# A change to a kernel

A Trainium2 kernel in Tile. Each change is traced through the code before it is run; then its result is given, and at the end why.

## The inputs

From the reference program:

~~~python
D_MODEL = 2048
BATCH = 1
SEQ = 512
DEPTH = 1
CHUNK = 64
PLE_DIM = 256
EPS = 1e-6
A_HEADS = 8
A_HEAD_DIM = 128
A_WIDTH = A_HEADS * A_HEAD_DIM
IDX_HEADS = 16
IDX_DIM = 64
TOPK_MAX = 256
R_HEADS = 8
R_KEY_DIM = 128
R_VAL_DIM = 128
R_WIDTH = R_HEADS * R_VAL_DIM
ROPE_BASE = 10000.0
N_BUCKETS = 32
MAX_DISTANCE = 128
SPLITS = (A_WIDTH, A_WIDTH, A_WIDTH, A_WIDTH,
          IDX_HEADS * IDX_DIM, IDX_DIM, IDX_HEADS,
          R_HEADS * R_KEY_DIM, R_HEADS * R_KEY_DIM,
          R_WIDTH, R_WIDTH,
          D_MODEL, D_MODEL)
IN_WIDTH = int(sum(SPLITS))
SPLIT_POINTS = tuple(int(s) for s in np.cumsum(SPLITS)[:-1])
kernel_name = 'hybrid_dsa_retention_gated_block'
_drawn_inputs = setup_inputs
def setup_inputs(seed: int = 0) -> dict:
    key = jax.random.key(seed)
    ks = jax.random.split(key, 14)
    f32 = jnp.float32
    x = jax.random.normal(ks[0], (BATCH, SEQ, D_MODEL), f32)
    p = jax.random.normal(ks[1], (DEPTH, BATCH, SEQ, PLE_DIM), f32)
    offsets = jax.random.randint(ks[2], (BATCH, 1), 0, 64) * CHUNK
    positions = (offsets + jnp.arange(SEQ)[None, :]).astype(jnp.int32)
    w_in = jax.random.normal(ks[3], (DEPTH, D_MODEL, IN_WIDTH), f32) * D_MODEL ** -0.5
    norm_gain = 1.0 + 0.02 * jax.random.normal(ks[4], (DEPTH, D_MODEL), f32)
    w_a_out = jax.random.normal(ks[5], (DEPTH, A_WIDTH, D_MODEL), f32) * A_WIDTH ** -0.5
    w_b_out = jax.random.normal(ks[6], (DEPTH, R_WIDTH, D_MODEL), f32) * R_WIDTH ** -0.5
    w_o = jax.random.normal(ks[7], (DEPTH, D_MODEL, D_MODEL), f32) * D_MODEL ** -0.5
    ret_gn_gain = 1.0 + 0.02 * jax.random.normal(ks[8], (DEPTH, R_WIDTH), f32)
    w_ple = jax.random.normal(ks[9], (DEPTH, PLE_DIM, D_MODEL), f32) * PLE_DIM ** -0.5
    w_ple_gate = jax.random.normal(ks[10], (DEPTH, D_MODEL, D_MODEL), f32) * D_MODEL ** -0.5
    rel_bias = 0.5 * jax.random.normal(ks[11], (N_BUCKETS, A_HEADS), f32)
    final_gain = 1.0 + 0.02 * jax.random.normal(ks[12], (D_MODEL,), f32)
    return {'x': x, 'p': p, 'positions': positions, 'w_in': w_in, 'norm_gain': norm_gain,
            'w_a_out': w_a_out, 'w_b_out': w_b_out, 'w_o': w_o, 'ret_gn_gain': ret_gn_gain,
            'w_ple': w_ple, 'w_ple_gate': w_ple_gate, 'rel_bias': rel_bias,
            'final_gain': final_gain}
def setup_inputs(seed=0):
    import zlib
    import numpy as np
    out = dict(_drawn_inputs(seed))
    spreads = {}
    factors = {'norm_gain': 4.383, 'ret_gn_gain': 8.0, 'rel_bias': 3.247, 'final_gain': 2.908}
    for name, (base, spread) in spreads.items():
        noise = np.random.default_rng([zlib.crc32(name.encode()), seed]).standard_normal(out[name].shape)
        drawn = base * np.exp(spread * noise) if base else spread * noise
        out[name] = __import__('jax').numpy.asarray(drawn.astype(out[name].dtype))
    for name, factor in factors.items():
        out[name] = (out[name] * factor).astype(out[name].dtype)
    return out
~~~

## The kernel

This version passes the check below. Parts that the changes do not touch are left out, as marked.

~~~python
import collections
import contextlib
import heapq
import math
import concourse.bass as bass
import concourse.tile as tile
from concourse import mybir
F32 = mybir.dt.float32
F32R = mybir.dt.float32r
BF = mybir.dt.bfloat16
F16 = mybir.dt.float16
I32 = mybir.dt.int32
AF = mybir.ActivationFunctionType
OP = mybir.AluOpType
L = 512
D = 2048
KT = D // 128
NH = 8
NT = L // 128
EPS = 1e-6
NEG = -1e30
TOFF = [0, 128, 384, 768]
# ... lines 23 to 30 left out
def block_kernel(tc, xT, pT, posb, posq, w_in, w_v, w_r0, w_r1, w_ik, w_a, w_b, w_o, w_ple, w_gate,
                 w_gt, w_pt, fgb, tab, gains, cst, dec, out, out_a, out_b):
    nc = tc.nc
    pe, dve, act, pool, sp = nc.tensor, nc.vector, nc.scalar, nc.gpsimd, nc.sync
    with contextlib.ExitStack() as ctx:
        cp = ctx.enter_context(tc.tile_pool(name="consts", bufs=1))
        up = ctx.enter_context(tc.tile_pool(name="slots", bufs=U_BUFS))
        bp = ctx.enter_context(tc.tile_pool(name="big", bufs=BIG_BUFS))
        wp = ctx.enter_context(tc.tile_pool(name="weights", bufs=W_BUFS))
        sm = ctx.enter_context(tc.tile_pool(name="small", bufs=8))
        pp = ctx.enter_context(tc.tile_pool(name="psum", bufs=8, space=bass.MemoryType.PSUM))
        dp = ctx.enter_context(tc.tile_pool(name="dram", bufs=1, space=bass.MemoryType.DRAM))
        if MANUAL:
            ctx.enter_context(tc.manual_schedule())
        def U(name, dt=F32):
            return up.tile([128, L], dt, name=name, tag="u")
# ... lines 47 to 52 left out
        def tok(t):
            return slice(128 * t, 128 * t + 128)
# ... lines 55 to 61 left out
        def raw(src, k0, nk, cols, plus=None):
            raws.append((src, k0, nk, cols, plus))
            return len(raws) - 1
        def block(src, chunks, cols=128):
            ids, k0 = [], 0
            for nk in chunks:
                ids.append(len(units))
                units.append((raw(src, k0, nk, cols), None, nk, cols))
# ... lines 70 to 79 left out
        def block_wide_pair(s1, s2):
# ... lines 81 to 86 left out
            for r, plus in ((t, (s1, 0)), (w11, None), (w21, None), (w22, None), (t, (s1, 8)), (t, None), (s, None)):
                units.extend((r[n], plus and (plus[0], plus[1] + k), 2, 512) for n, k in enumerate(ks))
# ... lines 89 to 91 left out
        def add_block(r, b):
            src, k0 = b
            _, _, nk, cols, _ = raws[r]
            pool.dma_start(out=view(raw_tiles[r], nk, cols), in_=src[:, k0:k0 + nk, :], accum_op=OP.add)
        def load_to(n):
            need = max((u[0] for u in units[:n]), default=-1) + 1
            while state["raw"] < need:
                i = state["raw"]
                src, k0, nk, cols, plus = raws[i]
                if nk * cols <= L and i < 4:
                    t = U("wraw4").rearrange("p (a c) -> p a c", c=128)
                elif i in in_big:
                    t = B("wt").rearrange("p (a c) -> p a c", c=128)
                else:
                    t = wp.tile([128, 8, 128], F32, name="wraw", tag="wraw", bufs=RAW_BUFS)
                sp.dma_start(view(t, nk, cols), src[:, k0:k0 + nk, :])
# ... lines 108 to 111 left out
        def split_to(n, lag=1):
            while state["split"] < min(n, len(units)):
# ... lines 114 to 122 left out
                elif nk * cols == L and i > u_ik[-1]:
# ... lines 124 to 130 left out
                def rest(r=r, plus=plus, l=l, raw=raw, h=h):
# ... lines 132 to 136 left out
                    elif plus is not None:
# ... lines 138 to 145 left out
        waiting = collections.deque()
        soon = []
        tick = [0, 0]
        def later(n, f):
            if n <= 0:
                return f()
            tick[1] += 1
            heapq.heappush(soon, (tick[0] + n, tick[1], f))
        def step():
# ... lines 155 to 160 left out
            elif bg and not waiting and (tick[0] % state["rate"] == 0 or state["owed"]):
# ... lines 162 to 207 left out
        RUNS = [(n, part) for part, ns in enumerate(((0, 1), (0, 1), (2, 3), (2, 3, 4), (4, 5), (5, 6), (6,)))
# ... lines 209 to 212 left out
        def gemm_pair(ids, X, done, late=False, turned=False):
            p, v, q, r = (P("ps_" + n) for n in ("p", "v", "q", "r"))
            E = {}
            def copy(n, src):
                E[n] = U(n)
                act.activation(E[n], src, AF.Copy)
# ... lines 219 to 255 left out
            for at, (n, part, ks) in enumerate(runs):
                at = max(at - 4, 0) if late else at
                i, o = ids[n], banks[n]
                if at in SPLIT_AT and not (late and at == 2):
                    split_to(ids[0] + SPLIT_AT[at], 5 if at == 2 else 1)
                if at in LOAD_AT:
                    load_to(ids[LOAD_AT.index(at)] + AHEAD + LOADS)
                if waiting and state["banks"] and 4 <= at <= 9:
# ... lines 264 to 266 left out
                for k in ks:
# ... lines 268 to 270 left out
                    for j, (co, src) in enumerate(moving):
                        pe.matmul(o[:, co], w[:, k], src, start=(n < 4 and begin and k == 0 and j == 0),
# ... lines 273 to 278 left out
        def combos(lo, hi, name, keep=None):
            X = {n: [None] * 8 for n in PRODUCTS}
            T = {}
            def parts(n, k, src, sign=1.0):
                t = U(name + n, F32R)
                act.activation(t[:, LO], src, AF.Copy, scale=sign)
                if sign > 0:
                    dve.tensor_sub(t[:, HI], src, t[:, LO].bitcast(F32))
                else:
                    dve.scalar_tensor_tensor(t[:, HI], src, sign, t[:, LO].bitcast(F32), op0=OP.mult, op1=OP.subtract)
                dst = keep and keep(n, k)
                if dst is None:
                    X[n][k] = t
                else:
                    later(6, lambda: sp.dma_start(dst, t.bitcast(F32)))
# ... lines 294 to 300 left out
            def one(k, i):
# ... lines 302 to 304 left out
                elif i == 1:
                    sums(k)
                    parts("s3", k, T[k][1][:, LO])
                elif i == 2:
# ... lines 309 to 315 left out
        def residual_sums(raw, parts):
            X = {n: [None] * 8 for n in PRODUCTS}
            T = {}
            def high(n, k, src, sign):
                t = X[n][k] = U("r" + n, F32R)
                act.activation(t[:, LO], src, AF.Copy, scale=sign)
            def low(n, k, src, sign):
                t = X[n][k]
                if sign > 0:
                    dve.tensor_sub(t[:, HI], src, t[:, LO].bitcast(F32))
                else:
                    dve.scalar_tensor_tensor(t[:, HI], src, sign, t[:, LO].bitcast(F32), op0=OP.mult, op1=OP.subtract)
# ... lines 328 to 372 left out
        for k in range(KT):
            if k in (1, 2, 3, 4, 5, 7, 9, 11, 13, 15):
                load_to(state["raw"] + 1)
            if k < 10:
                t = U("xk")
                sp.dma_start(t, xT[:, k, :])
                xs.append(t)
            elif k % 2 == 0:
                t = B("xk2")
                sp.dma_start(t[:, 0:1024].rearrange("p (a c) -> p a c", a=2), xT[:, k:k + 2, :])
# ... lines 383 to 396 left out
        def rms_acc(src, k, c=ALL):
            sq = U("sq")
            act.activation(sq[:, c], src, AF.Square)
# ... lines 400 to 411 left out
        def x_split(k):
            h = U("hh", F32R)
            l = U("hl", F32R)
            act.activation(h, xs[k], AF.Copy, scale=ng[:, k:k + 1])
            dve.scalar_tensor_tensor(l, xs[k], ng[:, k:k + 1], h.bitcast(F32), op0=OP.mult, op1=OP.subtract)
            hparts.append((h, l))
        def rstd_nat(name, ts=range(NT)):
            ps = P("ps_ms")
            for t in ts:
                pe.matmul(ps[:, t:t + 1], acc[0][:, tok(t)], ones[:, 0:1], start=True, stop=True)
            r = cp.tile([128, NT], F32, name=name)
# ... lines 423 to 426 left out
        def bcast(r, name, ts=range(NT)):
            ps = P("ps_bc")
            n = slice(ts[0], ts[-1] + 1)
            rh, rl = (sm.tile([128, NT], F32R, name=v, tag=v, bufs=1) for v in ("rh", "rl"))
            dve.tensor_copy(rh[:, n], r[:, n])
            dve.tensor_sub(rl[:, n], r[:, n], rh[:, n].bitcast(F32))
            for t in ts:
                for i, v in enumerate((rh, rl)):
                    pe.matmul(ps[:, tok(t)], v[:, t:t + 1].to_broadcast([128, 128]), identr, start=(i == 0), stop=(i == 1))
# ... lines 436 to 445 left out
        sp.dma_start(cs, cst)
        sp.dma_start(pos_i, posb)
        sp.dma_start(posq_i, posq)
        sp.dma_start(tb, tab)
# ... lines 450 to 467 left out
        R = {}
# ... lines 469 to 471 left out
        later(12, lambda i=ix[2]: i.extend(iq_split(ps_iqs[2])))
        def f_sum():
            dve.tensor_add(acc[0], acc[0], acc[1])
        def f_rnat():
            R["nat"] = rstd_nat("r_nat")
            acc[0] = acc[1] = None
            r2w = cp.tile([128, NT], F32, name="r2w")
# ... lines 479 to 481 left out
        wq = cp.tile([128, NT, 16], F32, name="wq")
        def f_keys1():
            ps = P("ps_kn")
            for t in range(NT):
                pe.transpose(ps[:, tok(t)], kraw[:, tok(t)], ident)
            kn = U("kn")
            kst = S("kst", 24)
            kmv = S("kmv", 8)
            for t in range(NT):
                c = slice(128 * t, 128 * t + 64)
                dve.tensor_scalar(kn[:, c], ps[:, c], R["nat"][:, t:t + 1], None, op0=OP.mult)
                dve.tensor_scalar(wq[:, t, :], ps[:, 128 * t + 64:128 * t + 80], R["r2w"][:, t:t + 1], None,
                                  op0=OP.mult)
                dve.bn_stats(kst[:, 6 * t:6 * t + 6], kn[:, c])
# ... lines 496 to 499 left out
            pool.tensor_tensor(krs, krs, mhalf[:, 0:NT], op=OP.pow)
            R["k"] = kn, kmv, krs
        def f_keys2():
            kn, kmv, krs = R["k"]
            kd = U("kd")
            for t in range(NT):
                c = slice(128 * t, 128 * t + 64)
                for s in range(2):
                    dve.tensor_scalar(kd[:, 128 * t + 64 * s:128 * t + 64 * s + 64], kn[:, c],
                                      kmv[:, 2 * t:2 * t + 1], krs[:, t:t + 1], op0=OP.subtract, op1=OP.mult)
            R["kd"] = kd
        def f_values():
            v = U("rvx")
            for t in range(NT):
                act.activation(v[:, 48 * t:48 * t + 48], R["pkn"][:, 128 * t + 80:128 * t + 128], AF.Copy,
                               scale=R["nat"][:, t:t + 1])
            n = 0
            for i in range(2):
                src = v[:, 0:192].rearrange("p (t c) -> p t c", c=48)[:, :, n:n + L - RV[i]]
                dst = rd[i, :, :, RV[i]:].rearrange("t p c -> p t c")
                later(6, lambda dst=dst, src=src: sp.dma_start(dst, src))
                n += L - RV[i]
        def f_keys3():
            ps = P("ps_kT")
            for t in range(NT):
                pe.transpose(ps[:, tok(t)], R["kd"][:, tok(t)], ident)
# ... lines 526 to 579 left out
        def f_rope2():
# ... lines 581 to 585 left out
            act.activation(ct, ang, AF.Sin, scale=-1.0, bias=halfpi)
            dve.tensor_scalar(st[0:64, :], st[0:64, :], -1.0, None, op0=OP.mult)
            R["ct"], R["st"] = ct, st
        rd = dp.tile([2, NT, 128, L], F32, name="rd")
# ... lines 590 to 599 left out
        def index_score(n, lhsT, t):
# ... lines 601 to 603 left out
            q = lhsT[:, tok(t)]
# ... lines 605 to 615 left out
        def index_tile(m, ix):
            if m > 1:
                todo.extend(N3)
            for s in range(2):
                for t in range(1, NT):
# ... lines 621 to 623 left out
        x_at = {nk: hd[i] for i, nk in enumerate(x_away)}
        xn = {}
        def xn_load(k):
            for i in (k, k + 8):
                xn[i] = U("xn")
                sp.dma_start(xn[i], xT[:, i, :])
# ... lines 630 to 642 left out
        def f_masks():
            for t in range(1, NT):
# ... lines 645 to 672 left out
            q = 4 * gs[i // 4] + i % 4
            act.activation(bias_e[b][i // per][:, ln * (i % per):ln * (i % per + 1)], relf[:, :ln], AF.Sign,
                           bias=thr[:, q:q + 1])
        def bias_mm(b):
            t, gs = b
            ln = 128 * (t + 1)
            mk = bias_e.pop(b)
            per = 1024 // ln
            ps = P("ps_bias")
            for n in range(len(gs)):
                for i in range(2):
                    for j in range(4):
                        m = 4 * n + j
                        pe.matmul(ps[32 * j:32 * j + 32, ln * n:ln * n + ln], d2[:, i, :], mk[m // per][:, ln * (m % per):ln * (m % per + 1)],
                                  start=(i == 0), stop=(i == 1), tile_position=(0, 32 * j))
            return ps
        def bias_out(b, ps):
            t, gs = b
            ln = 128 * (t + 1)
            e = U("bev")
            act.activation(e[:, :ln * len(gs)], ps[:, :ln * len(gs)], AF.Copy, scale=d_back)
            for n, g in enumerate(gs):
                dst = bass.AP(tensor=scr.tensor, offset=scr.offset + 16 * (g % 8) * 1280 + TOFF[t],
                              ap=[[1280, 16], [128 * 1280, NH], [1, ln]])
                later(14 + 4 * n, lambda dst=dst, n=n: pool.dma_start(out=dst, in_=e[:, ln * n:ln * n + ln]))
        def bias_banks(banks):
            for b, ps in [(b, bias_mm(b)) for b in banks]:
                bias_out(b, ps)
        rounds = [lambda r=r, t=t: topk_round(t, r == 15) for r in range(16) for t in range(1, NT)]
        bg.append(lambda: xn_load(0))
        for k in range(8):
            bg.extend(x_steps(k))
        bg.extend([lambda: None] * 3)
        bg.extend(rounds)
        bg.append(lambda: state.update(rate=BG_RATES[3]))
        banks = [(t, tuple(range(8 * t + g, 8 * t + g + n))) for t, n in reversed(tuple(enumerate((4, 2, 1, 1))))
                 for g in range(0, 8, n)]
        for n in range(0, len(banks), 4):
            run = banks[n:n + 4]
            bg.extend([lambda b=b, i=i, j=j: bias_mask(b, i, j > 1) for j, b in enumerate(run)
                       for i in range(4 * len(b[1]))])
            bg.append(lambda run=run: waiting.append(run))
        def split(src, name, lag=0, gain=None):
            h = U(name + "h", F32R)
            l = U(name + "l", F32R)
            def low():
                if gain is None:
                    dve.tensor_sub(l, src, h.bitcast(F32))
                else:
                    dve.scalar_tensor_tensor(l, src, gain, h.bitcast(F32), op0=OP.mult, op1=OP.subtract)
            later(lag, lambda: act.activation(h, src, AF.Copy, scale=1.0 if gain is None else gain))
            later(lag and lag + 1, low)
            return h, l
        def three(o, lhs, rhs, cl, cr):
            pe.matmul(o, lhs[0][:, cl], rhs[0][:, cr], start=True, stop=False)
            pe.matmul(o, lhs[0][:, cl], rhs[1][:, cr], start=False, stop=False)
            pe.matmul(o, lhs[1][:, cl], rhs[0][:, cr], start=False, stop=True)
        def values(ids, n, each=lambda s: None):
            pss = [P("ps_vn") for _ in range(NT)]
            seq = ksteps(ids)
            for s, (i, k) in enumerate(seq):
                if k == 0:
                    split_to(i + AHEAD)
                    load_to(i + AHEAD + LOADS)
                h, l = loaded[i]
                a, b = hparts[s]
                for t in range(NT):
                    o = pss[t][:, 0:n]
                    pe.matmul(o, a[:, tok(t)], h[:, k], start=(s == 0), stop=False)
                    pe.matmul(o, a[:, tok(t)], l[:, k], start=False, stop=False)
                    pe.matmul(o, b[:, tok(t)], h[:, k], start=False, stop=(s == KT - 1))
                    step()
                each(s)
            return pss
        def normal(ps, t, n):
            v = U("rv")
            act.activation(v[:, 0:n], ps[:, 0:n], AF.Copy, scale=R["nat"][:, t:t + 1])
            return v[:, 0:n]
        yd, bd, zd, qd, kd = (dp.tile([NH, 128, L], F32, name=n) for n in ("yd", "bd", "zd", "qd", "kd"))
        vd = dp.tile([2, 7, 128, L], F32, name="vd")
        krd = dp.tile([NH, 128, 384], F32, name="krd")
        def retention(h):
            hc = slice(128 * (h % 4), 128 * (h % 4) + 128)
            g128 = (1.0 - 2.0 ** (-5.0 - h)) ** 128
            dect, rv = U("dect"), U("rvh")
            later(24, lambda: sp.dma_start(dect[:, 0:257], dec[:, h, :]))
            later(32, lambda: sp.dma_start(rv.rearrange("p (t c) -> p t c", t=NT),
                                           rd[h // 4, :, :, hc].rearrange("t p c -> p t c")))
            ct, st = R["ct"], R["st"]
            E = {}
            def rotate(i, o):
                E[i] = o
                b = U("rb")
                act.activation(b[0:64, :], o[64:128, :], AF.Copy)
                act.activation(b[64:128, :], o[0:64, :], AF.Copy)
                later(3, lambda: dve.tensor_mul(o, o, ct))
                later(5, lambda: dve.tensor_mul(b, b, st))
                later(7, lambda: dve.tensor_add(o, o, b))
                if i:
                    for n, f in steps:
                        later(n, f)
            def queries():
                E["qt"] = U("qt")
                dve.tensor_mul(E["qt"][:, 0:384].rearrange("p (t q) -> p t q", t=3),
                               E[0][:, 128:].rearrange("p (t q) -> p t q", t=3),
                               dect[:, None, 128:256].to_broadcast([128, 3, 128]))
            def scores():
                ps = E["ps"] = P("ps_rs")
                for t in range(NT):
                    pe.matmul(ps[:, tok(t)], E[1][:, tok(t)], E[0][:, tok(t)], start=True, stop=True)
            def decay():
                at = E["at"] = U("at")
                dve.tensor_mul(at.rearrange("p (t q) -> p t q", t=NT), E["ps"].rearrange("p (t q) -> p t q", t=NT),
                               dect[:, None, 0:128].to_broadcast([128, NT, 128]))
            def turn(src, n, name):
                b = U(name)
                w = 32 * n
                dve.transpose(out=b[:, 0:4 * w].rearrange("p (j t c) -> p t j c", j=4, t=n),
                              in_=src[:, 0:4 * w].rearrange("p (t j c) -> p t j c", t=n, j=4))
                return b[:, 0:4 * w]
            def send(b, dst):
                w = b.shape[1] // 4
                for i in range(4):
                    sp.dma_start(dst.rearrange("(j r) (i x) -> i r j x", j=4, i=4)[i],
                                 b[32 * i:32 * i + 32, :].rearrange("r (j x) -> r j x", j=4))
            def keys(i):
                if i == 0:
                    E["kb"] = turn(E[1], 3, "kb")
                elif i == 1:
                    send(E["kb"], krd[h])
                elif i == 2:
                    E["kr"] = U("kr")
                    sp.dma_start(E["kr"][:, 0:384], krd[h])
                else:
                    E["kn"] = U("kn")
                    act.activation(E["kn"][:, 0:384].rearrange("p (t i c) -> p i t c", t=3, i=4),
                                   E["kr"][:, 0:384].rearrange("p (i t c) -> p i t c", i=4, t=3),
                                   AF.Copy, scale=dect[:, 256:257])
            def states(i):
                if i == 0:
                    ps = E["ps"] = P("ps_kv")
                    for t in range(3):
                        pe.matmul(ps[:, tok(t)], E["kn"][:, tok(t)], rv[:, tok(t)], start=True, stop=True)
                elif i == 1:
                    E["s"] = U("state")
                    act.activation(E["s"][:, 0:128], E["ps"][:, 0:128], AF.Copy)
                else:
                    for t in (1, 2):
                        dve.scalar_tensor_tensor(E["s"][:, tok(t)], E["s"][:, tok(t - 1)], g128, E["ps"][:, tok(t)],
                                                 op0=OP.mult, op1=OP.add)
            def values_out(t):
                if t == 0:
                    E["py"] = P("ps_y")
                    E["st"] = S("gst", 24)
                    E["mv"] = S("gmv", 8)
                o = E["py"][:, tok(t)]
                pe.matmul(o, E["at"][:, tok(t)], rv[:, tok(t)], start=True, stop=(t == 0))
                if t:
                    pe.matmul(o, E["qt"][:, tok(t - 1)], E["s"][:, tok(t - 1)], start=False, stop=True)
            def norm():
                st, mv, py = E["st"], E["mv"], E["py"]
                for t in range(NT):
                    dve.bn_stats(st[:, 6 * t:6 * t + 6], py[:, tok(t)])
                for t in range(NT):
                    dve.bn_aggr(mv[:, 2 * t:2 * t + 2], st[:, 6 * t:6 * t + 6])
                rs = S("grs", 4)
                dve.tensor_scalar(rs, mv.rearrange("p (t c) -> p t c", c=2)[:, :, 1], EPS, None, op0=OP.add)
                pool.tensor_tensor(rs, rs, mhalf[:, 0:NT], op=OP.pow)
                E["rs"] = rs
            def scale():
                mv, rs = E["mv"], E["rs"]
                yn = U("yn")
                for t in range(NT):
                    dve.tensor_scalar(yn[:, tok(t)], E["py"][:, tok(t)], mv[:, 2 * t:2 * t + 1], rs[:, t:t + 1],
                                      op0=OP.subtract, op1=OP.mult)
                E["yn"] = yn
            def back(i):
                if i == 0:
# ... lines 851 to 861 stand in the diff
            if s in X_BACK:
                n, k = x_wanted.popleft()
                Xh[n][k] = U("h" + n, F32R)
                sp.dma_start(Xh[n][k].bitcast(F32), x_at[n, k])
        for i in range(2):
            for t, ps in enumerate(values(u_rv[i], RV[i], x_load if i else lambda s: None)):
                later(3 * t, lambda i=i, t=t, ps=ps: act.dma_start(rd[i, t, :, 0:RV[i]], normal(ps, t, RV[i])))
        state["rate"] = BG_RATES[1]
        def value_out(i, t, f, x, y, lags, big=False):
            def store(j, v):
                (pool if big and j % 2 else act).dma_start(out=vd[i, j], in_=v)
            if big and t < NT - 1:
                b = B("avhl", F32R)
                a, l, h = b[:, 0:L].bitcast(F32), b[:, 0:L], b[:, L:2 * L]
            else:
                a = U("av")
            f(a, x, y)
            if t == NT - 1:
                return later(lags[2], lambda: store(6, a))
            if not big:
                h, l = U("avh", F32R), U("avl", F32R)
            later(lags[0], lambda: act.activation(h, a, AF.Copy))
            later(lags[1], lambda: dve.tensor_sub(l, a, h.bitcast(F32)))
            later(lags[2], lambda: store(2 * t, h.bitcast(F32)))
            later(lags[2] + 4, lambda: store(2 * t + 1, l.bitcast(F32)))
        def values_pair(ids):
            banks = {}
            E = {}
            def copy(n, b):
                E[n] = [U(n) for _ in range(2)]
                for j in range(2):
                    act.activation(E[n][j], banks[b][j], AF.Copy)
            def out(f, b, n, i, half, at=(0, 0), *rest):
                for j in range(2):
                    later(at[j], lambda j=j: value_out(i, 2 * half + j, f, banks[b][j], E[n][j], *(rest or ((2, 3, 10),))))
            def last():
                copy("e3", "p")
                out(dve.tensor_sub, "p", "pv", 1, 1, (2, 6), (6, 9, 22), True)
                out(dve.tensor_add, "r", "e3", 1, 0, (10, 16), (6, 9, 22), True)
            after = {
                0: lambda: copy("pv", "v"),
                1: lambda: copy("e1", "p"),
                2: lambda: out(dve.tensor_sub, "q", "e1", 0, 0),
                4: lambda: copy("e2", "p"),
                5: lambda: out(dve.tensor_sub, "v", "e2", 0, 1),
                6: last,
            }
            for n, b in enumerate("vpqrpvp"):
                if b not in banks:
                    banks[b] = [P("ps_v" + b) for _ in range(2)]
                seq = ksteps(ids[n])
                for s, (i, k) in enumerate(seq):
                    if k == 0:
                        split_to(i + AHEAD)
                        load_to(i + AHEAD + LOADS)
                    x_load(KT + 8 * n + s)
                    h, l = loaded[i]
                    x = Xh[PRODUCTS[n]][s]
                    for j in range(2):
                        a, c = x[:, tok(j)], x[:, tok(2 + j)]
                        o = banks[b][j]
                        pe.matmul(o, a, h[:, k], start=(n < 4 and s == 0), stop=False, skip_group_check=True)
                        pe.matmul(o, a, l[:, k], start=False, stop=False, skip_group_check=True)
                        pe.matmul(o, c, h[:, k], start=False, stop=(s == 7), skip_group_check=True)
                        step()
                if n in after:
                    after[n]()
        values_pair(u_av)
        state["rate"] = BG_RATES[2]
        sgb, sga, mbs = (dp.tile([16, 128, L], F32, name=n) for n in ("sgb", "sga", "mbs"))
        def hold(on):
            state["hold"] = on
        def gate_pair(ids, finish):
            t = B("go")
            outs = [t[:, 0:512], t[:, 512:1024]]
            have = [0, 0]
            def done(c0, c1, i, q):
                o = outs[i]
                dve.tensor_add(o[:, q], c0, c1)
# ... lines 941 to 944 left out
        def to(dst, func):
            def finish(i, o):
                act.activation(o, o, func)
                act.dma_start(dst[i], o)
# ... lines 949 to 959 left out
        for n, u in enumerate(u_rz):
# ... lines 961 to 967 left out
            def y_load(y=y, n=n):
                for i in range(2):
                    sp.dma_start(y[:, L * i:L * i + L], yd[2 * n + i])
            later(16 if n else 0, y_load)
            gate_pair(u, b_out)
        for h in range(NH):
            def qk_out(i, o, h=h):
                if i == 0:
                    act.activation(o, o, AF.Copy, scale=128.0 ** -0.5)
# ... lines 977 to 980 left out
        def attention_head(h):
            hc = slice(128 * (h % 4), 128 * (h % 4) + 128)
# ... lines 983 to 985 left out
            def loads():
                for n, d in (("aq", qd), ("ak", kd)):
                    E[n] = U(n)
                    sp.dma_start(E[n], d[h])
                E["bm"] = B("bm")
                sp.dma_start(E["bm"], scr[h])
            def mask():
                dve.tensor_add(E["bm"], E["bm"], mneg)
            def values_load(i):
                if h % 4 == 0:
# ... lines 996 to 999 left out
                    sp.dma_start(t.bitcast(F32) if i < 6 else t, vd[h // 4, i])
# ... lines 1001 to 1004 left out
            def logits(t):
                ln = 128 * (t + 1)
                ps = P("ps_l")
                if t:
                    three(ps[:, :ln], E["aqs"], E["aks"], tok(t), slice(0, ln))
                else:
                    pe.matmul(ps[:, :ln], E["aq"][:, tok(t)], E["ak"][:, 0:ln], start=True, stop=True)
                lg = E["bm"][:, TOFF[t]:TOFF[t] + ln]
                dve.tensor_tensor_reduce(out=lg, in0=ps[:, :ln], in1=lg, scale=1.0, scalar=-3e38,
                                         op0=OP.add, op1=OP.max, accum_out=mx[:, t:t + 1])
            def exps():
                nm = S("nm", 4)
                dve.tensor_scalar(nm, mx, -1.0, None, op0=OP.mult)
                for t in range(NT):
                    lg = E["bm"][:, TOFF[t]:TOFF[t] + 128 * (t + 1)]
                    act.activation(lg, lg, AF.Exp, bias=nm[:, t:t + 1], accum_out=sums[:, t:t + 1])
            def normalize():
                ri = S("ri", 4)
                dve.reciprocal(ri, sums)
                for t in range(NT):
                    lg = E["bm"][:, TOFF[t]:TOFF[t] + 128 * (t + 1)]
                    act.activation(lg, lg, AF.Copy, scale=ri[:, t:t + 1])
            def turn(i):
                ps = E["pt", i] = P("ps_pt")
                js = [(0, t) for t in range(4)] if i == 0 else [(1, 1), (1, 2), (1, 3), (3, 3)] if i == 1 \
                    else [(2, 2), (2, 3)]
                for n, (j, t) in enumerate(js):
                    pe.transpose(ps[:, tok(n)], E["bm"][:, TOFF[t] + 128 * j:TOFF[t] + 128 * j + 128], ident)
# ... lines 1033 to 1044 left out
            seq = [(0, 0, 0)] + [(a, b, j) for j in range(1, NT - 1) for a, b in ((0, 0), (0, 1), (1, 0))] \
                + [(0, 0, 3), (0, 1, 0), (1, 0, 0)]
            def outs(n):
# ... lines 1048 to 1050 left out
                for i in range(3 * n, min(3 * n + 3, len(seq))):
                    a, b, j = seq[i]
                    if j == NT - 1:
                        pe.matmul(po[:, 384:], E["v"][2][:, hc], E["p3"][:, 0:128], start=False, stop=False)
                    else:
                        pe.matmul(po[:, 128 * j:], E["v"][a][j][:, hc], E["p"][b][:, JOFF[j]:JOFF[j] + L - 128 * j],
# ... lines 1057 to 1060 left out
            def gate(i):
                if i == 0:
                    E["z"] = U("z")
                    sp.dma_start(E["z"], zd[h])
                elif i == 1:
# ... lines 1066 to 1068 left out
            steps = [(-18, loads), (-5, lambda: parts("aq")), (-4, lambda: parts("ak")), (1, mask)]
            steps += [(2 * i, lambda i=i: values_load(i)) for i in range(7)]
            steps += [(n, lambda t=t: logits(t)) for t, n in enumerate((6, 7, 8, 9))]
            steps += [(10, exps), (13, normalize), (15, lambda: gate(0))]
            steps += [(19, lambda i=i: turn(i)) for i in range(3)]
            steps += [(n, lambda i=i: high(i)) for i, n in enumerate((20, 20, 21))]
            steps += [(n, lambda i=i: low(i)) for i, n in enumerate((21, 21, 22))]
            steps += [(n, lambda i=i: outs(i)) for i, n in enumerate((25, 25, 27, 27))]
            steps += [(29, lambda: gate(1)), (30, lambda: gate(2))]
            return steps
        bparts = []
        def b_load(h):
            t = U("bk")
            sp.dma_start(t, bd[h])
# ... lines 1083 to 1093 left out
        def gate_load(m):
            if m < 16:
                gates.append(U("sg"))
                sp.dma_start(gates[-1], sgb[m])
# ... lines 1098 to 1102 left out
        def project_b(m):
# ... lines 1104 to 1107 left out
            later(4, lambda: sp.dma_start(mbs[m], s))
# ... lines 1109 to 1112 left out
        for m in PAIRED:
            t = B("sm")
            s, o = t[:, 0:512], t[:, 512:1024]
            sp.dma_start(s, sga[m])
            sp.dma_start(o, mbs[m])
# ... lines 1118 to 1128 left out
        for m in range(8):
# ... lines 1130 to 1134 left out
            for i in range(2):
                sp.dma_start(xc[i], xT[:, m + 8 * i, :])
# ... lines 1137 to 1140 left out
            if m == 7:
                todo.extend([None] * 24)
                for k in range(2):
                    t = U("pk")
                    sp.dma_start(t, pT[:, k, :])
# ... lines 1146 to 1153 left out
        for n, k in enumerate(SUM_ORDER):
            for i, at in ((0, 0), (2, 2), (3, 5)):
                later(18 + 8 * n + at, lambda k=k, i=i: r_sums(k, i))
# ... lines 1157 to 1179 left out
        def pw_load(m):
            t = ypair[m // 2] = B("pw2")
            sp.dma_start(t[:, BOTH], pwd[m // 2])
# ... lines 1183 to 1188 left out
        def finish_pair(n, s):
# ... lines 1190 to 1199 left out
            def gains(i):
                act.activation(half(y, i), half(y, i), AF.Copy, scale=fg[:, 2 * n + i:2 * n + i + 1])
            def sums():
# ... lines 1203 to 1206 left out
                sp.dma_start(ysd[n], y[:, BOTH])
            at = DONE_AT[0 if n < ME // 2 - 1 else 2 if n == MF // 2 - 1 else 1]
            for i, f in zip(at, (mul, own, add, squares, lambda: gains(0), lambda: gains(1), sums)):
# ... lines 1210 to 1229 left out
        for n, u in enumerate(u_ep):
# ... lines 1231 to 1233 left out
        sp.dma_start(fgn, fgb)
        def y_load(m):
            if m < 6:
                ys[m] = U("y")
                sp.dma_start(ys[m], half(ysd[m // 2], m % 2))
            elif m % 2 == 0:
                t = ypair[m // 2] = B("y2")
                sp.dma_start(t[:, BOTH], ysd[m // 2])
                ys[m], ys[m + 1] = half(t, 0), half(t, 1)
        def p_load(k):
            t = U("pk")
            sp.dma_start(t, pT[:, k, :])
# ... lines 1246 to 1255 left out
        def turn_r():
            ps = P("ps_rn")
            for j in range(4):
                pe.transpose(ps[:, tok(j)], ys[MF + j][:, C3], ident)
# ... lines 1260 to 1269 left out
        def wide(ids, parts, pss, ms, natural):
            seq = ksteps(ids)
            for s, (i, k) in enumerate(seq):
# ... lines 1273 to 1279 left out
                for ps, j in zip(pss, ms):
# ... lines 1281 to 1284 left out
                    else:
                        pe.matmul(ps[:, A], h[:, k, tok(j)], a, start=first, stop=False)
                        pe.matmul(ps[:, A], h[:, k, tok(j)], b, start=False, stop=False)
                        pe.matmul(ps[:, A], l[:, k, tok(j)], a, start=False, stop=last)
# ... lines 1289 to 1306 left out
            sq_add(j)
        for j in range(4):
            y = ys[MF + j]
            act.activation(y[:, A], y[:, A], AF.Copy, scale=fg[:, MF + j:MF + j + 1])
        F = {}
        def a_rms():
            F["ra"] = rstd_nat("ra", range(3))
        def a_bc():
            F["ba"] = bcast(F["ra"], "ba", range(3))
        def a_out(m):
            e, b = (pool, F["ba"][0]) if m in (2, 5, 8, 11, 14) else (dve, F["ba"][1])
            e.tensor_mul(ys[m][:, A], ys[m][:, A], b[:, A])
            if m < 6:
                sp.dma_start(out[:, m, :], ys[m][:, A])
            elif m % 2:
                t = ypair[m // 2][:, 0:2 * L].rearrange("p (a c) -> p a c", a=2)
                o = out[:, m - 1:m + 1, :] if m < MF else out_a[:, m - MF - 1:m - MF + 1, :]
                sp.dma_start(o, t[:, :, A])
        todo.extend([None] * 6 + [a_rms, None, None, a_bc])
        todo.extend([lambda m=m: (a_out(m), a_out(m + 1)) for m in range(0, 16, 2)])
        pg, pw = P("ps_tg"), [P("ps_tw") for _ in range(2)]
        wide(u_t[0], rparts, [pg], [0], True)
        s = U("sg")
        act.activation(s, pg, AF.Sigmoid)
        act.activation(wact[:, 0:1], ones[:, 0:1], AF.Sqrt)
        seq = ksteps(u_t[1])
        split_to(len(units))
        for c, o in zip((LO, HI), pw):
            for n, (i, k) in enumerate(seq):
                h, l = loaded[i]
                a, b = pparts[n][0][:, C3], pparts[n][1][:, C3]
                pe.matmul(o[:, LO], a, h[:, k, c], start=(n == 0), stop=False)
                pe.matmul(o[:, LO], a, l[:, k, c], start=False, stop=False)
                pe.matmul(o[:, LO], b, h[:, k, c], start=False, stop=(n == 1))
                step()
        drain()
        pns = [P("ps_yn") for _ in range(MF // 4)]
        for m in range(MF):
            pe.transpose(pns[m // 4][:, tok(m % 4)], ys[m][:, C3], ident)
        sq = U("sq")
        for i, c in enumerate((LO, HI)):
            dve.tensor_mul(s[:, c], pw[i][:, LO], s[:, c])
            dve.tensor_add(s[:, c], s[:, c], rn[:, c])
            act.activation(sq[:, c], s[:, c], AF.Square, accum_out=r3[:, i:i + 1])
        e = r3[:, 2:3]
        dve.scalar_tensor_tensor(e, r3[:, 0:1], 1.0 / D, e, op0=OP.mult, op1=OP.add)
        rms, rl = cp.tile([128, 1], F32, name="rms"), cp.tile([128, 1], F32, name="rl")
        act.activation(rms, r3[:, 1:2], AF.Sqrt, scale=1.0 / D, bias=e)
        sf = U("sf")
        dve.tensor_mul(sf, s, fgn)
        dve.reciprocal(rl, rms)
        for c in (LO, HI):
            act.activation(sf[:, c], sf[:, c], AF.Copy, scale=rl)
        sp.dma_start(out_b[:, MF * 128:MF * 128 + 256], sf[:, LO])
        for q in range(MF // 4):
            if q == 1:
                sp.dma_start(out_b[:, MF * 128 + 256:], sf[:, HI])
            o = U("yo")
            if q == 1:
                act.activation(o, pns[q], AF.Copy, scale=rl)
            else:
                dve.tensor_scalar(o, pns[q], rl, None, op0=OP.mult)
            (sp, act, sp)[q].dma_start(out_b[:, L * q:L * q + L], o)
RV = 480, 496
MF = 12
ME = 4
DONE_AT = (1, 2, 3, 6, 7, 8, 9), (3, 5, 8, 25, 31, 34, 36), (3, 5, 8, 18, 20, 21, 23)
SUM_ORDER = (0, 1, 2, 3, 5, 6, 7, 4)
U_BUFS = 69
BIG_BUFS = 5
W_BUFS = 3
RAW_BUFS = 7
IN_RAWS = 2
AHEAD = 3
LOADS = 5
BG_RATE = 4
BG_RATES = (2, 5, 40, 7, 5)
ADD_LAG = 24
X_AWAY = 4
X_BACK = (4, 6, 8, 10, 12, 14, 22, 24, 26, 28, 30, 32)
HEAD = 13
WARM = 10
MANUAL = True
THR = [None, -90, -63, -45, -31, -22, -15, -11, -7, -6, -5, -4, -3, -2, -1, 0,
       1, 2, 3, 4, 5, 6, 7, 8, 12, 16, 23, 32, 46, 64, 91]
ROW = [15, 14, 13, 12, 11, 10, 9, 8, 7, 6, 5, 4, 3, 2, 1, 0,
       17, 18, 19, 20, 21, 22, 23, 24, 25, 26, 27, 28, 29, 30, 31]
def _layout(x, p, positions, w_in, norm_gain, w_a_out, w_b_out, w_o, ret_gn_gain,
            w_ple, w_ple_gate, rel_bias, final_gain):
    import numpy as np
    f32 = np.float32
    def tiles(w, c=128):
        k, n = w.shape
        return np.ascontiguousarray(w.reshape(k // 128, 128, n // c, c).transpose(2, 1, 0, 3))
    def chans(v):
        return v.reshape(-1, 128).T
    w = np.asarray(w_in)[0]
    o = {}
    o["xT"] = np.ascontiguousarray(np.asarray(x)[0].T.reshape(KT, 128, L).transpose(1, 0, 2))
    o["pT"] = np.ascontiguousarray(np.asarray(p)[0, 0].T.reshape(2, 128, L).transpose(1, 0, 2))
    pos = np.asarray(positions)[0]
    o["posb"] = np.ascontiguousarray(np.broadcast_to(pos[None, :], (128, L)))
    o["posq"] = np.ascontiguousarray(np.repeat(pos.reshape(128, 4).T, 32, axis=0))
    o["w_in"] = np.concatenate([tiles(w[:, a:b]) for a, b in
                                ((0, 2048), (3072, 5120), (5200, 7248), (8272, 13392))])
    o["w_v"] = tiles(w[:, 2048:3072], 512)
    rv = w[:, 7248:8272].reshape(D, 2, 512)
    for i in range(2):
        o[f"w_r{i}"] = tiles(rv[:, i, :RV[i]], RV[i])[0]
    o["w_ik"] = np.ascontiguousarray(
        np.concatenate([w[:, 5120:5200], rv[:, 0, RV[0]:], rv[:, 1, RV[1]:], w[:, 4096:4480]],
                       axis=1).reshape(KT, 128, 512).transpose(1, 0, 2))
    o["w_a"] = tiles(np.asarray(w_a_out)[0])
    o["w_b"] = tiles(np.asarray(w_b_out)[0])
    o["w_o"] = tiles(np.asarray(w_o)[0])
    o["w_ple"] = np.ascontiguousarray(
        np.asarray(w_ple)[0].reshape(2, 128, 16, 128).transpose(1, 2, 0, 3).reshape(128, 32, 128))
    o["w_gate"] = tiles(np.asarray(w_ple_gate)[0])
    o["w_gt"] = tiles(np.asarray(w_ple_gate)[0][:, 1536:], 512)
    o["w_pt"] = tiles(np.asarray(w_ple)[0][:, 1536:], 512)
    o["fgb"] = np.ascontiguousarray(np.broadcast_to(np.asarray(final_gain)[None, 1536:], (128, 512)))
    tab = np.asarray(rel_bias)
    t = np.zeros((128, 66), f32)
    for q in range(4):
        for b in range(31):
            t[32 * q + b, 8 * q:8 * q + 8] = tab[ROW[b]]
            t[32 * q + b, 32 + 8 * q:40 + 8 * q] = tab[ROW[b - 1]]
        t[32 * q:32 * q + 32, 64] = [-1e9] + [i - 0.5 for i in THR[1:]] + [1e9]
        t[32 * q:32 * q + 32, 65] = [1.0] + [-1.0] * 31
    o["tab"] = t
    o["gains"] = np.ascontiguousarray(np.concatenate(
        [chans(np.asarray(norm_gain)[0]), chans(np.asarray(final_gain)), chans(np.asarray(ret_gn_gain)[0])], axis=1))
    c = np.zeros((128, 130), f32)
    c[:, :128] = np.eye(128)
    c[:, 128] = np.tile((10000.0 ** (-np.arange(64) / 64.0)).astype(f32), 2)
    c[:, 129] = math.pi / 2
    o["cst"] = c
    s = np.arange(128)[:, None]
    q = np.arange(128)[None, :]
    dec = np.zeros((128, NH, 257))
    for h in range(NH):
        g = math.log(1.0 - 2.0 ** (-5.0 - h))
        dec[:, h, :128] = np.where(q // 64 >= s // 64, np.exp(g * np.abs(q - s)), 0.0) * 128.0 ** -0.5
        dec[:, h, 128:256] = np.exp(g * (q + 1.0))
        dec[:, h, 256] = np.exp(g * (127.0 - s[:, 0])) * 128.0 ** -0.5
    o["dec"] = dec.astype(f32)
    return o
OUTS = {"y": (128, MF, 384), "ya": (128, 16 - MF, 384), "yb": (128, D)}
def _assemble(y, ya, yb):
    import numpy as np
    def rows(t):
        return t.transpose(2, 1, 0).reshape(t.shape[2], -1)
    return np.concatenate([np.concatenate([rows(y), rows(ya)], axis=1), yb])[None]
def kernel(**inputs):
    import numpy as np
    import concourse.bacc as bacc
    from concourse.bass_utils import run_bass_kernel_spmd
    arrays = _layout(**inputs)
    nc = bacc.Bacc("TRN2", target_bir_lowering=False, num_devices=1, dynamic_dma_scratch_size=1024)
    args = [nc.dram_tensor(n, a.shape, mybir.dt.from_np(a.dtype), kind="ExternalInput").ap()
            for n, a in arrays.items()]
    for n, shape in OUTS.items():
        args.append(nc.dram_tensor(n, shape, F32, kind="ExternalOutput").ap())
# ... lines 1470 to 1473 left out
~~~

## The check

Each version is built for the chip and then run in the instruction-level simulator with its race detector on. The run must end, and the outputs must be finite and agree with the reference within bounds. A version can fail by a data race, a semaphore race, a deadlock, NaN or inf, wrong values, a read of memory that it has not written, or a refusal by the build. The simulator fills memory that was never written with NaN and refuses most reads of bytes that still belong to an earlier tile. Tile gives a tile its slot at its first write; tiles of one tag take their slots in the order in which the code first writes them, while other ready work may be reordered; a deadlock over slots is found when the kernel is built.

## Change 1, to the kernel above

~~~diff
--- before.py
+++ after.py
@@ -851,11 +851,11 @@
                     E["yb"] = turn(E["yn"], NT, "yb")
                 else:
                     send(E["yb"], yd[h])
-            steps = [(11, lambda: keys(0)), (20, lambda: keys(1)), (27, lambda: keys(2))]
-            steps += [(24, scores), (28, decay), (44, queries), (50, lambda: keys(3))]
-            steps += [(n, lambda i=i: states(i)) for i, n in enumerate((53, 55, 57))]
-            steps += [(66, lambda t=t: values_out(t)) for t in range(NT)]
-            steps += [(72, norm), (83, scale), (87, lambda: back(0)), (97, lambda: back(1))]
+            steps = [(11, lambda: keys(0)), (22, lambda: keys(1)), (55, lambda: keys(2))]
+            steps += [(24, scores), (28, decay), (32, queries), (73, lambda: keys(3))]
+            steps += [(n, lambda i=i: states(i)) for i, n in enumerate((79, 81, 83))]
+            steps += [(91, lambda t=t: values_out(t)) for t in range(NT)]
+            steps += [(97, norm), (110, scale), (130, lambda: back(0)), (138, lambda: back(1))]
             return rotate
         x_wanted = collections.deque(x_away)
         def x_load(s):
~~~

### Trace

1. The diff has one hunk, inside `retention(h)`: only the lags in `steps` change.
   - `keys(1)` 20→22, `keys(2)` 27→55, `keys(3)` 50→73.
   - `queries` 44→32; `scores` 24 and `decay` 28 stay.
   - `states` 53/55/57→79/81/83; `values_out` 66→91.
   - `norm` 72→97, `scale` 83→110, `back` 87/97→130/138.
   - Touched: tag "u" tiles (`kb kr kn qt at state yn yb`, plus the ends of `dect` and `rvh`), the end of the tag "b" tile `go`, PSUM tiles `ps_kv ps_y`, small tiles `gst gmv grs`, and DRAM tiles `krd` and `yd`. No shape or operand changes.

2. Is every producer still called before its consumer within one head?
   - `step` takes work from a heap keyed on tick, then on a counter.
   - The new order is 11 `kb`, 22 send, 24 `scores`, 28 `decay`, 32 `queries`, 55 load, 73 `kn`, 79 `ps_kv`, 81 first state, 83 remaining states, 91 `values_out`, 97, 110, 130, 138.
   - `values_out` needs `at` (28), `qt` (32), `s` (81, 83) and `rv`, all earlier. `keys(3)` needs `E["kr"]` from 55. The four equal entries at 91 keep their counter order, so t=0 creates `E["py"]` first. No name is missing.

3. `E["ps"]` is used twice: could `decay` read `ps_kv`, or `states` read `ps_rs`? The score bank is bound at 24 and read at 28; the KV bank is bound at 79 and read at 81 and 83. The intervals are disjoint, as they were at 24/28 and 53/57.

4. `queries` moves earlier: are E[0] and `dect` ready?
   - The rotation ends at `later(7, lambda: dve.tensor_add(o, o, b))`, and `steps` start only from `rotate` with i=1. E[0] was rotated by then or in the same call, so 32 is after it.
   - `dect` is loaded 24 ticks after `retention` is called. `decay` at 28 already reads it, and `queries` now follows at 32.

5. Is the `krd` round trip ordered? Four `sp.dma_start` writes go out at 22 and the load at 55. The Trainium skill's DMA page says two DMAs on one queue are not ordered without a completion wait. Here `krd` is a `dp.tile`, and Tile emits the wait from its dependency history. The gap of 33 ticks only makes that wait cheaper.

6. `yd[h]` is now written at 138. Could a later `y_load` be emitted before that write and read unwritten DRAM?
   - `y_load` for n reads `yd[2 * n + i]`, n=0 at once and later n after 16 ticks.
   - Seven products of eight k each suggest about 56 ticks per `gemm_pair`; the placement of `step()` and the head loop is left out.
   - Taking the heads directly before `u_rz`, head 7 starts its steps near tick 0 and writes at 138, while n=3 reads near 3·56+16=184. Head 5 writes near 26 and n=2 reads near 128. Head 1 writes near −198 and n=0 reads at 0. On this estimate all reads follow their writes.

7. Does PSUM pressure grow into a cycle?
   - `ps_rs` is held 4 ticks, as before; `ps_kv` is held 4, as before; `ps_y` goes from 17 ticks (66–83) to 19 (91–110).
   - At 56 ticks per head the phases are 24–28, 23–27 and 35–54. The first two overlap between heads, so at most two retention banks are live.
   - `gemm_pair` takes four of eight. Six fit unless bias banks land there, and `state["banks"]` is set in unseen lines.

8. Small tiles: `gmv` lives 13 ticks, less than one estimated head, so few of its slots can be live. The body of `S` is left out.

9. Are the 69 "u" slots enough?
   - Lifetimes per head: `at` 38→63, `qt` 22→59, `kr` 23→18, `yn` 4→20, `yb` 10→8. `dect` gains 23 and `rvh` gains 25.
   - If `retention` is called one gemm ahead, the sum rises from about 306 to 429 slot-ticks, or about two more slots on average.
   - Folded at 56 ticks, phase 0–7 rises from about 8 tiles (`rb` ×2, `dect`, `rvh` ×2, `qt`, `at`, `state`) to about 10 (second `dect`, `kr` and `yn` added, `state` gone).
   - The operand tiles of the products may take up to 56 slots, leaving about 13 for this and the `gemm_pair` copies. The count of tiles held there is in left-out lines, so no excess is shown; the margin is thin.

10. Finding: the printed dependencies, names and PSUM tiles all hold. The riskiest access is the `yd[7]` write at 138, which the estimated read near 184 follows; the main threat is a slot cycle over tag "u" at build. No printed line proves such a cycle, so the forecast is a pass, with deadlock as the chief alternative.

Verdict before the run: it passes the check (chance of passing: 62 in 100).

### Result

The version deadlocked.

~~~text
DeadlockException: Deadlock detected!
Tile kn_6992 (needed by I-6993, InstActivation from kernel.py::808) is waiting for a slot of tag 'u' of pool 'slots' (bufs=69); all of that tag's slots are held by at_6826, ct_1473, dect_6511, e1_6979, ha11_1326, ha11_1550, ha11_1628, ha11_1728, ha11_1809, ha11_1893, ha11_1974, ha11_2041, ha12_1329, ha12_1553, ha12_1631, ha12_1731, ha12_1812, ha12_1896, ha12_1977, ha12_2044, ha22_1858, ha22_1861, ha22_1938, ha22_2022, ha22_2025, ha22_2091, ha22_2206, ha22_2274, hs1_1842, hs1_1915, hs1_1923, hs1_2007, hs1_2074, hs1_2080, hs1_2227, hs1_2304, hs2_1800, hs2_1845, hs2_1926, hs2_1966, hs2_2010, hs2_ [cut]
Tile wraw_7187 (needed by I-7188, InstDMACopy from kernel.py::107) is waiting for a slot of tag 'wraw' (without tag= or offset=, a tile's tag is its name) of pool 'weights' (bufs=7); all of that tag's slots are held by wraw_6718, wraw_6751, wraw_6930, wraw_6957, wraw_6984, wraw_7012, wraw_7160.
If the tiles on a line above must be live at the same time, raise bufs= for their tag or give some of them another tag.
  line 1470, in kernel: with tile.TileContext(nc) as tc:
~~~

## Why change 1 failed

Another version passed the same check. Against the failing version (the hunks that bear on the fault; 3 others are left out):

~~~diff
--- before.py
+++ after.py
@@ -751,15 +751,23 @@
         yd, bd, zd, qd, kd = (dp.tile([NH, 128, L], F32, name=n) for n in ("yd", "bd", "zd", "qd", "kd"))
         vd = dp.tile([2, 7, 128, L], F32, name="vd")
         krd = dp.tile([NH, 128, 384], F32, name="krd")
+        def blocks(b, src, n):
+            w = 32 * n
+            dve.transpose(out=b[:, 0:4 * w].rearrange("p (j t c) -> p t j c", j=4, t=n),
+                          in_=src[:, 0:4 * w].rearrange("p (t j c) -> p t j c", t=n, j=4))
+        def send(dst, b, i):
+            sp.dma_start(dst.rearrange("(j r) (i x) -> i r j x", j=4, i=4)[i],
+                         b[32 * i:32 * i + 32, 0:dst.shape[1]].rearrange("r (j x) -> r j x", j=4))
         def retention(h):
             hc = slice(128 * (h % 4), 128 * (h % 4) + 128)
             g128 = (1.0 - 2.0 ** (-5.0 - h)) ** 128
-            dect, rv = U("dect"), U("rvh")
+            dect = U("dect")
             later(24, lambda: sp.dma_start(dect[:, 0:257], dec[:, h, :]))
-            later(32, lambda: sp.dma_start(rv.rearrange("p (t c) -> p t c", t=NT),
-                                           rd[h // 4, :, :, hc].rearrange("t p c -> p t c")))
             ct, st = R["ct"], R["st"]
             E = {}
+            def own_values():
+                rv = E["rv"] = U("rvh")
+                sp.dma_start(rv.rearrange("p (t c) -> p t c", t=NT), rd[h // 4, :, :, hc].rearrange("t p c -> p t c"))
             def rotate(i, o):
                 E[i] = o
                 b = U("rb")
@@ -848,14 +846,16 @@
                 E["yn"] = yn
             def back(i):
                 if i == 0:
-                    E["yb"] = turn(E["yn"], NT, "yb")
-                else:
-                    send(E["yb"], yd[h])
-            steps = [(11, lambda: keys(0)), (22, lambda: keys(1)), (55, lambda: keys(2))]
-            steps += [(24, scores), (28, decay), (32, queries), (73, lambda: keys(3))]
-            steps += [(n, lambda i=i: states(i)) for i, n in enumerate((79, 81, 83))]
-            steps += [(91, lambda t=t: values_out(t)) for t in range(NT)]
-            steps += [(97, norm), (110, scale), (130, lambda: back(0)), (138, lambda: back(1))]
+                    E["yb"] = U("yb")
+                    blocks(E["yb"], E["yn"], NT)
+                else:
+                    send(yd[h], E["yb"], i - 1)
+            steps = [(9, queries), (24, scores), (28, decay), (40, own_values)]
+            steps += [(n, lambda i=i: keys(i)) for i, n in enumerate(KEYS_AT)]
+            steps += [(n, lambda i=i: states(i)) for i, n in enumerate(STATES_AT)]
+            steps += [(OUT_AT[0], lambda t=t: values_out(t)) for t in range(NT)]
+            steps += [(OUT_AT[1], norm), (OUT_AT[2], scale)]
+            steps += [(n, lambda i=i: back(i)) for i, n in enumerate(OUT_AT[3:])]
             return rotate
         x_wanted = collections.deque(x_away)
         def x_load(s):
@@ -1385,6 +1385,9 @@
 X_AWAY = 4
 X_BACK = (4, 6, 8, 10, 12, 14, 22, 24, 26, 28, 30, 32)
 HEAD = 13
+KEYS_AT = (29, 32, 32, 33, 33, 46, 70)
+STATES_AT = (72, 74, 76)
+OUT_AT = (78, 82, 90, 104, 128, 130, 132, 134)
 WARM = 10
 MANUAL = True
 THR = [None, -90, -63, -45, -31, -22, -15, -11, -7, -6, -5, -4, -3, -2, -1, 0,
~~~

The message shows a slot cycle over tag `u`. `kn` at `I-6993` needs a slot while all 69 are held, `at_6826`, `dect_6511`, `ct_1473` and `e1_6979` among them.

In the failing `steps`, `keys(3)` writes `kn` at 73 instead of 50, and `values_out` runs at 91 instead of 66. `at` and `qt` can be freed only by `values_out`, which follows `kn`; `dect`'s last reader is the stalled instruction itself (`scale=dect[:, 256:257]`). So these holders wait behind `kn`. The `wraw` wait is likely downstream.

The budget is tight. The list shows eight tiles each of `ha11`, `ha12`, `ha22` and `hs1`; seven products of eight make 56, and `ct` with (likely) `st` makes 58, leaving 11. At tick 73 the head itself holds `dect`, `rvh`, `at`, `qt` and `kr` and asks for `kn`. The message lists the holders in alphabetical order up to its cut, and it shows one `at`, one `dect` and the copy `e1`, so no other head's `dect` held a slot then. The remaining holders stand past the cut, and the printed lines do not settle which they are.

The repair writes `rvh` in `own_values` at 40 after rotation, not 32 ticks after `retention` is called, and runs `values_out`, which ends `at`, `qt` and `rvh`, at 78 instead of 91. The last entry of `KEYS_AT` puts `kn` at 70, if the left-out body of `keys` still ends with it. `at` and `rvh` thus hold their slots for a shorter time; no printed hunk changes `U_BUFS`.

On a chip. The build stops while the instructions are being ordered, so no program exists and nothing reaches a chip.

The trace in hindsight. Step 9 went wrong. It found 10 retention tiles in its fold and "about 13" free slots, then stopped at "no excess is shown".

The 13 left out tiles that sit beside the 56 operands. `ct, st = R["ct"], R["st"]` are read by every `rotate`, so they stay live for all heads; with both in tag `u`, as the message confirms for `ct`, 11 remain. The step also named the `gemm_pair` copies (`E[n] = U(n)`) but never added one to the 10. Together the two additions fill the space on its own numbers.

Its fold looked at phase 0–7 only. The instant to test was 73, where `kn` must get a slot while `dect`, `at` and `qt` cannot be released without it. The average of two extra slots says nothing about that peak; the 123 added slot-ticks themselves recount correctly. The fold also counts a second `dect`, while the message lists only one, so the assumed spacing of the heads does not describe the instant that failed.

Step 10 named the slot cycle as the main threat but ranked the closed `yd` read as the riskiest access.

To carry over. When a change stretches lags so that tiles in a shared tag are held longer, add up every live tile of the tag, long-lived tables and copies included, at each new first write, and ask which holders can be freed only after that write.
